# A change to a kernel

A Trainium2 kernel in Tile. Each change is traced through the code before it is run; then its result is given, and at the end why.

## The inputs

From the reference program:

~~~python
D_MODEL = 1024
BATCH = 1
SEQ = 256
DEPTH = 2
CHUNK = 64
Q_BLOCK = 128
MEM_LEN = 256
GMLP_BLOCK = 128
A_GROUPS = 4
A_CH = 128
A_WIDTH = A_GROUPS * A_CH
B_HEADS = 4
B_HEAD_DIM = 128
B_WIDTH = B_HEADS * B_HEAD_DIM
C_HEADS = 4
C_QK_DIM = 64
C_V_DIM = 2 * C_QK_DIM
C_WIDTH = C_HEADS * C_V_DIM
D_GROUPS = 8
D_WIDTH = 512
CONV_W = 3
EVEN_IN = 2 * A_WIDTH + 3 * B_WIDTH + B_HEADS
ODD_IN = 2 * (2 * C_HEADS * C_QK_DIM) + C_WIDTH + 3 * D_WIDTH
EVEN_MIX = A_WIDTH + B_WIDTH
ODD_MIX = C_WIDTH + D_WIDTH
M_HEADS = 4
M_HEAD_DIM = D_MODEL // M_HEADS
D_FF = 2816
N_EXPERTS = 8
TOP_K = 2
D_FF_EXPERT = 3584
REL_BUCKETS = 32
REL_MAX_DIST = 128
EPS = 1e-6
N_EVEN = (DEPTH + 1) // 2
N_ODD = DEPTH // 2
HEAD_DIM = 128
RET_HEADS = D_MODEL // (2 * HEAD_DIM)
RET_DK = HEAD_DIM
RET_DV = HEAD_DIM
HGRN_HEADS = D_MODEL // (2 * HEAD_DIM)
HGRN_DK = HEAD_DIM
HGRN_DV = HEAD_DIM
RET_WIDTH = RET_HEADS * RET_DV
HGRN_WIDTH = HGRN_HEADS * HGRN_DV
RET_QK_W = RET_HEADS * RET_DK
def setup_inputs(seed=0):
    out = dict(first_inputs(seed))
    for name, value in second_inputs(seed + 1).items():
        if name != "x":
            out[name + "_2"] = value
    return out
def setup_inputs(seed=0):
    import zlib
    import numpy as np
    out = dict(_drawn_inputs(seed))
    spreads = {}
    factors = {'norm_mem_q': 3.057,
     'norm_mem_kv': 3.335,
     'diff_lambda_q1': 5.048,
     'ret_norm_w_2': 8.0,
     'hgrn_norm_w_2': 8.0,
     'hgrn_lb_logits_2': 8.0,
     'norm1_w_2': 5.809,
     'norm2_w_2': 6.62,
     'ada_b_2': 3.301,
     'conv_b_2': 34.26,
     'final_norm_w_2': 7.366}
    for name, (base, spread) in spreads.items():
        noise = np.random.default_rng([zlib.crc32(name.encode()), seed]).standard_normal(out[name].shape)
        drawn = base * np.exp(spread * noise) if base else spread * noise
        out[name] = __import__('jax').numpy.asarray(drawn.astype(out[name].dtype))
    for name, factor in factors.items():
        out[name] = (out[name] * factor).astype(out[name].dtype)
    return out
~~~

## The kernel

This version passes the check below. Parts that the changes do not touch are left out, as marked.

~~~python
import math
from contextlib import ExitStack, nullcontext
import numpy as np
import concourse.bass as bass
from concourse import mybir
F32 = mybir.dt.float32
# ... lines 7 to 13 stand in the diff
PSUM = bass.MemoryType.PSUM
DRAM = bass.MemoryType.DRAM
P, S, D = 128, 256, 1024
EPS = 1e-6
DFF = 2816
DFE = 3584
NE = 8
NEG = -1.0e30
# ... lines 22 to 31 stand in the diff
    parts = []
    def put(name, a):
        a = np.asarray(a, np.float32).reshape(P, -1)
        off = sum(q.shape[1] for q in parts)
        _COLS[name] = (off, a.shape[1])
        parts.append(a)
    put("ones", np.ones((P, P)))
    put("ident", np.eye(P))
    put("tri", (i[:, None] <= j2[None, :]))
    put("stri", (i[:, None] < i[None, :]))
    put("cmask", np.where(i[None, :] <= i[:, None], 0.0, NEG))
    put("iota", np.broadcast_to(i[None, :], (P, P)))
    lev = []
    s_, t_ = i[:, None], i[None, :]
    for m in (64, 32, 16, 8, 4, 2, 1):
        base = (t_ // (2 * m)) * (2 * m)
# ... lines 48 to 53 stand in the diff
    put("decay", np.where(rel >= 0, g[None, :, None] ** np.maximum(rel, 0), 0.0))
    inv = (np.float32(10000.0) ** (-np.arange(0, P, 2, dtype=np.float32) / np.float32(P))).astype(np.float32)
    ang = (j2[None, :].astype(np.float32) * inv[:, None]).astype(np.float32).astype(np.float64)
    c, s = np.cos(ang), np.sin(ang)
    put("ropec", np.concatenate([c, c], 0))
    put("ropes", np.concatenate([-s, s], 0))
    put("perm", (i[:, None] == (i[None, :] + 64) % P))
    rb = np.arange(512) - 255
    n = np.abs(rb)
    big = np.minimum(15, 8 + np.floor(np.log(np.maximum(n, 1) / 8.0) / math.log(16.0) * 8.0 + 1e-9))
    bucket = np.where(rb > 0, 16, 0) + np.where(n < 8, n, big).astype(np.int64)
# ... lines 65 to 71 stand in the diff
         'ada_b_2', 'c_2', 'hgrn_lb_logits_2', 'norm1_w_2', 'norm2_w_2', 'ret_norm_w_2', 'hgrn_norm_w_2',
         'conv_w_2', 'conv_b_2', 'final_norm_w_2']
_VOFF = {}
_ROWS = {}
def _layout(inputs):
# ... lines 77 to 82 left out
    rows, off = [], 0
# ... lines 84 to 91 left out
    def k_tiles(a):
        return np.reshape(a, (8, P, -1)).transpose(1, 0, 2)
    row("fw", k_tiles(inputs['even_w_in'][0, :, 2560:2564]))
    row("fb", per_partition(inputs['fox_b_f']))
    row("rw", k_tiles(inputs['router_w'][0]))
    row("rb", np.concatenate([inputs['rel_bias'], np.zeros((P - 32, 4), np.float32)], 0))
    row("lam", np.concatenate([per_partition(inputs['diff_lambda_' + n]) for n in ('q1', 'k1', 'q2', 'k2')], 1))
# ... lines 99 to 105 stand in the diff
        "mem_t": np.ascontiguousarray(np.reshape(inputs['mem'], (S, D)).T),
    }
class _Pair:
    def __init__(self, h, l):
        self.h, self.l = h, l
def block_kernel(tc, cst, *args, tap=None):
    nc = tc.nc
    V, A, T, G = nc.vector, nc.scalar, nc.tensor, nc.gpsimd
# ... lines 114 to 116 left out
    pp = es.enter_context(tc.tile_pool(name="persist", bufs=1))
    sp = es.enter_context(tc.tile_pool(name="small", bufs=2))
    ring = es.enter_context(tc.tile_pool(name="ring", bufs=1))
    ps = es.enter_context(tc.tile_pool(name="psum", bufs=4, space=PSUM))
    _n = [0]
    def nm(s):
        _n[0] += 1
        return f"{s}_{_n[0]}"
    def mmt(shape=(P, 512)):
        return ps.tile(list(shape), F32, tag="mm", name=nm("mm"))
    def att(shape=(P, 512)):
        return ps.tile(list(shape), F32, tag="at", name=nm("at"))
    spare = [None]
    side = [None, 0]
    ahead = {}
    split_ahead = {}
    pin = [None, 0, None]
    def load(key, r0, c0, nk=4, ncol=512, pieces=1, raw=None):
        if spare[0] is None and (key, r0, c0) in ahead:
            return ahead.pop((key, r0, c0))
        if raw is None:
            pool, nraw = (ring, 5) if spare[0] is None else (spare[0], 1)
            raw = pool.tile([P, nk, ncol], F32, tag="raw", name=nm("raw"), bufs=nraw)
        ap = w[key[0]]
        for i_ in key[1:]:
            ap = ap[i_]
        np_ = nk // pieces
        for i_ in range(pieces):
            nc.sync.dma_start(raw[:, i_ * np_:(i_ + 1) * np_, :], ap[r0 + i_ * np_ * P:r0 + (i_ + 1) * np_ * P,
                                                                    c0:c0 + ncol].rearrange("(k p) n -> p k n", p=P))
        return raw
# ... lines 148 to 152 left out
    vt_ = pp.tile([P, nvec], F32, name="vectors")
    rw_ = pp.tile([P, nrow], F32, name="rows")
# ... lines 155 to 166 left out
    def con(name, pool=None, eng=None):
        o, n = _COLS[name]
        if o + n <= ncore:
            return cc[:, o:o + n]
        t = pool.tile([P, n], F32, name="c_" + name, bufs=1)
        (eng or A).dma_start(t, cst[:, o:o + n])
        return t
    def rows(name, t, eng=None):
        o, n = _ROWS[name]
        (eng or nc.sync).dma_start(t, w["rows"][:, o:o + n])
    ident, tri, stri, cmask, iota, ones = (con(k) for k in ("ident", "tri", "stri", "cmask", "iota", "ones"))
# ... lines 178 to 183 left out
        V.tensor_scalar(m, ss, scale, EPS, op0=ALU.mult, op1=ALU.add)
        V.tensor_scalar(b, m.bitcast(I32), 1, None, op0=ALU.logical_shift_right)
# ... lines 186 to 192 left out
    def rsqrt_cols(ss, scale):
# ... lines 194 to 196 left out
        V.tensor_scalar(m, ss, scale, EPS, op0=ALU.mult, op1=ALU.add)
        V.tensor_scalar(b, m.bitcast(I32), 1, None, op0=ALU.logical_shift_right)
# ... lines 199 to 203 left out
        for _ in range(3):
            for t in range(2):
                V.scalar_tensor_tensor(qs[t], ys[t], h[:, t:t + 1], ys[t], op0=ALU.mult, op1=ALU.mult)
            for t in range(2):
                last = V.scalar_tensor_tensor(ys[t], qs[t], 1.5, ys[t], op0=ALU.add, op1=ALU.mult)
        pin[0], pin[2] = last, nc.cur_bb
        return ys
    def split(src, pool, tag, shape=None, bufs=None):
# ... lines 212 to 222 stand in the diff
                p_ = split(load(key, r0 + k * P, c0, 1, ncol), spare[0], "w", bufs=1)
                return p_.h[:, 0, :], p_.l[:, 0, :]
            return one
        if (key, r0, c0) in split_ahead:
            return split_ahead.pop((key, r0, c0))
        parts = []
        raw = load(key, r0, c0, nk, ncol)
        held = pin[0] is not None and pin[1] <= 0 and pin[2] is nc.cur_bb
        hold = tc.issue_after(pin[0].ins) if held else nullcontext()
        pin[1] -= 1
        with hold:
            for j in range(0, nk, 2):
                parts.append(split(raw[:, j:j + 2, :], ring, "w", bufs=5))
        if side[0] is not None:
            side[1] += 1
            if side[1] % 2 == 0:
                side[0](1)
        return lambda k: (parts[k // 2].h[:, k % 2, :], parts[k // 2].l[:, k % 2, :])
# ... lines 241 to 247 stand in the diff
        return [(f, k) for f in range(nf) for k in range(nk)]
    def fm_steps(ap, c0, X, ncol=512):
        nf = ncol // P
        banks = [mmt((P, 2, S)) for _ in range((nf + 1) // 2)]
        for kc in range(2):
            ck = chunk(ap, kc * 512, c0, ncol=ncol)
            todo = orders(nf, 4, kc == 0)
            for i, (f, k) in enumerate(todo):
                lastf = f % 2 == 1 or f == nf - 1
                kk = kc * 4 + k
                wh, wl = ck(k)
# ... lines 259 to 265 left out
    def tm_steps(ap, c0, X, ncol=512):
# ... lines 267 to 322 left out
        def rms(self):
            return rsqrt_cols(self.st[:, 0:2], 1.0 / D)
# ... lines 325 to 331 left out
    def stats_of(src, psf=None):
        return Stats(src, psf or att).all()
    def add_block(b, acc, gate=None):
# ... lines 335 to 342 left out
    def down(key, r0, nk, Y, y0, acc, first, last, gate=None, st=None):
# ... lines 344 to 357 left out
    def outproj(key, Y, order=(0, 1), gate=None):
        acc = [mmt((P, 2, S)) for _ in range(4)]
        st = Stats(x, att)
# ... lines 361 to 363 left out
    def normalise(src, Xt, scale, rb, shift=None):
# ... lines 365 to 379 left out
    def new_X():
        return _Pair(pp.tile([P, 8, S], F32R, tag="xh", name=nm("xh")),
                     pp.tile([P, 8, S], F32R, tag="xl", name=nm("xl")))
    def ybuf(dt=F32R, shape=(P, 8, S)):
        return pp.tile(list(shape), dt, tag="y", name=nm("y"), bufs=2)
    def norm(st, scale, shift=None):
        scale = st.scaled(scale)
        rb = st.rstd()
        pin[1] = 1
        X = normalise(st.src, new_X(), scale, rb, shift)
        st.finish()
        return X
    def lazy_proj(st, ap, c0, scale, shift, dst, post, tile_fns):
        scale = st.scaled(scale)
# ... lines 394 to 404 left out
        pin[1] = 2
# ... lines 406 to 413 left out
        for kc in range(2):
            ck = chunk(ap, kc * 512, c0)
            for f, k in orders(4, 4, kc == 0):
                kk = kc * 4 + k
                wh, wl = ck(k)
                fs = slice(f * P, (f + 1) * P)
                T.matmul(banks[f][:, 0:n], wh[:, fs], xu.h[:, kk, 0:n], start=kk == 0, stop=False)
                T.matmul(banks[f][:, 0:S], wh[:, fs], xu.l[:, kk, 0:S], start=False, stop=False)
                T.matmul(banks[f][:, 0:n], wl[:, fs], xu.h[:, kk, 0:n], start=False, stop=kk == 7)
        for f in range(4):
            if shift is not None:
                V.tensor_reduce(bc[:, f:f + 1], banks[f][:, S:S + 2], AX.X, ALU.add)
            V.tensor_mul(dst[:, f, :], banks[f][:, 0:S], rb)
            post(f, None if bc is None else bc[:, f:f + 1])
# ... lines 428 to 434 stand in the diff
        return pt
    kvs = {}
    def mem_norm(l, pool, mpool, tag):
        memt = mpool.tile([P, 8, S], F32, tag=tag, name=nm("memt"))
        nc.sync.dma_start(memt, w["mem_t"].rearrange("(k p) t -> p k t", p=P))
# ... lines 440 to 442 left out
        kvs["M"] = _Pair(pool.tile([P, 8, S], F32R, tag="mh", name=nm("mh")),
                         pool.tile([P, 8, S], F32R, tag="ml", name=nm("ml")))
        normalise(memt, kvs["M"], vec["norm_mem_kv"][:, l * 8:], kvs["rb"])
    def mem_kv(l, pool):
        M = kvs["M"]
# ... lines 448 to 459 left out
    def mem_attention(l, st, fill, after=None):
        fill(3)
        X = norm(st, vec["norm_mem_q"][:, l * 8:])
# ... lines 463 to 465 left out
        with tc.tile_pool(name=nm("ma"), bufs=2) as mp, tc.tile_pool(name=nm("mb"), bufs=1) as mq:
            for hg in range(2):
# ... lines 468 to 471 left out
                for qt in range(2):
                    lg = att((P, 2, S))
                    for h in range(2):
                        for dk in range(2):
                            T.matmul(lg[:, h, :], q[:, h * 2 + dk, qt * P:(qt + 1) * P],
                                     kT[:, hg * 4 + h * 2 + dk, :],
# ... lines 478 to 484 stand in the diff
                    o = att((P, 2, S))
                    hh = hg * 2 + h
                    for db in range(2):
                        for m in range(2):
                            T.matmul(o[:, db, :], vt[:, m, hh * 256 + db * P:hh * 256 + (db + 1) * P],
# ... lines 490 to 494 left out
    def softmax(lg, pr, nh, bias_fn=None):
# ... lines 496 to 498 left out
        V.tensor_reduce(mx, lg, AX.X, ALU.max, negate=True)
# ... lines 500 to 506 left out
    def even_mixer(st, kvp):
        wi = ("even_w_in", 0)
        Yp = _Pair(None, None)
        with tc.tile_pool(name="em", bufs=1) as ep:
# ... lines 511 to 513 left out
            X = lazy_proj(st, wi, 1536, vec["norm_mix"], None, k, lambda f, bias: None,
# ... lines 515 to 545 left out
            for qt in range(2):
                n = (qt + 1) * P
                pT = ep.tile([P, 2, 4, P], F32, tag="pT", name=nm("pT"))
                sb = ep.tile([P, 4, S], F32, tag="lg", name=nm("lg"))
                for hp in range(2):
# ... lines 551 to 562 left out
                    V.tensor_add(sb[:, hs, qt * P:n], lg[:, :, qt * P:n],
                                 cmask.rearrange("p (o n) -> p o n", o=1).to_broadcast([P, 2, P]))
                def with_cq(mx, qt=qt):
                    full = sp.tile([P, 4], F32, tag="cqf", name=nm("cqf"))
                    V.tensor_add(full, mx, ncq[:, qt, :])
                    V.tensor_sub(full, full, ncq[:, qt, :])
# ... lines 569 to 575 stand in the diff
                    for m in range(qt + 1):
                        T.matmul(o[:, h, :], vv[:, m, h * P:(h + 1) * P], pT[:, m, h, :],
                                 start=(h == 0 and m == 0), stop=(h == 3 and m == qt))
                qs = slice(qt * P, (qt + 1) * P)
                split_into(Yp.h[:, 4:8, qs], Yp.l[:, 4:8, qs], o)
# ... lines 581 to 595 left out
            for t, b in enumerate(proj_tm(wi, 512, X)):
# ... lines 597 to 603 left out
                for g in range(4):
                    gs = slice(g * P, (g + 1) * P)
                    V.scalar_tensor_tensor(v2[:, t, gs], v2[:, t, gs], r[:, g:g + 1], vg[:, gs],
                                           op0=ALU.mult, op1=ALU.mult)
            for t, b in enumerate(proj_tm(wi, 0, X)):
                u2 = ep.tile([P, 512], F32, tag="u2", name=nm("u2"))
                gelu2(b, u2)
                mx = att((P, 4, P))
                for g in range(4):
                    T.matmul(mx[:, g, :], wT[:, g, :], v2[:, t, g * P:(g + 1) * P], start=(g == 0), stop=(g == 3))
# ... lines 614 to 620 stand in the diff
    def ffn(X, wg, wu, wd, act, fp, gate=None, gb0=None):
        acc = [att((P, 2, S)) for _ in range(4)]
        st = Stats(x, mmt)
        pend = None
        nch = (DFF + 511) // 512
        for n in range(nch):
# ... lines 627 to 629 left out
            hid = _Pair(fp.tile([P, 4, S], F32R, tag="hh", name=nm("hh")),
                        fp.tile([P, 4, S], F32R, tag="hl", name=nm("hl")))
            if n > 0 or not gb0:
                gb = proj_fm(wg, n0, X, ncol=nc_)
# ... lines 634 to 647 left out
        t = fp.tile([P, 2, S], F32, tag="th", name=nm("th"))
        A.activation(t, b, AF.Tanh, scale=0.5)
        V.scalar_tensor_tensor(t, t, 1.0, b, op0=ALU.add, op1=ALU.mult)
# ... lines 651 to 668 left out
    def head_rstd(o, half):
# ... lines 670 to 672 left out
        V.tensor_reduce(ss, sq, AX.X, ALU.add)
        r = rsqrt(ss, 4, 1.0 / 128.0)
        if half:
# ... lines 676 to 682 stand in the diff
            A.activation(dh, src, AF.Copy, scale=gain[:, h:h + 1])
            V.scalar_tensor_tensor(dl, src, gain[:, h:h + 1], dh, op0=ALU.mult, op1=ALU.subtract)
    def odd_mixer(st, scr, fill):
        wi = ("odd_w_in", 0)
        fill(3)
        X = norm(st, vec["norm_mix"][:, 8:])
        fill(1)
        Yp = _Pair(None, None)
        with tc.tile_pool(name="om", bufs=1) as ep:
# ... lines 692 to 717 left out
            for qt in range(2):
                n = (qt + 1) * P
                o = att((P, 4, P))
                for hp in range(2):
                    hs = slice(hp * 2, hp * 2 + 2)
                    prs, rss = [], []
                    for mp in range(2):
                        pr = ep.tile([P, 2, S], F32, tag=f"pr{mp}", name=nm("pr"))
# ... lines 726 to 738 left out
                        prs.append(pr)
                        rss.append(rs)
                    V.tensor_scalar(rss[1], rss[1], nlam[:, 0:1], None, op0=ALU.mult)
                    V.tensor_mul(prs[0][:, :, 0:n], prs[0][:, :, 0:n],
                                 rss[0].rearrange("p (h o) -> p h o", o=1).to_broadcast([P, 2, n]))
                    for hh in range(2):
# ... lines 745 to 751 stand in the diff
                        for m in range(qt + 1):
                            T.matmul(o[:, h, :], pT[:, m, hh, :], v[:, m, h * P:(h + 1) * P],
                                     start=(h == 0 and m == 0), stop=(h == 3 and m == qt))
# ... lines 755 to 764 left out
            for i, b in enumerate(proj_fm(wi, 2048, X)):
# ... lines 766 to 774 left out
                split_into(Yp.h[:, 4 + 2 * i:6 + 2 * i, :], Yp.l[:, 4 + 2 * i:6 + 2 * i, :], yc)
            fill(4)
        return outproj(("odd_w_out", 0), Yp, order=(1, 0))
    def moe(st):
        with tc.tile_pool(name="moe", bufs=1) as ep:
            xg = ep.tile([P, 8, S], F32, tag="GT", name="xg")
# ... lines 781 to 787 stand in the diff
                T.matmul(lp[0:NE, 0:S], rwt[:, kk, :], xg[:, kk, :], start=(kk == 0), stop=(kk == 7))
            lgT = ep.tile([NE, S], F32, name="lgT")
            V.tensor_copy(lgT, lp[0:NE, 0:S])
            lt = att()
# ... lines 792 to 799 stand in the diff
                for c in range(2):
                    pt = mmt()
# ... lines 802 to 807 stand in the diff
            for t in range(2):
                V.max(top[:, t, :], lg[:, t, :])
                V.max_index(idx[:, t, :], top[:, t, :], lg[:, t, :])
            V.tensor_copy(idf, idx[:, :, 0:2])
            sel = ep.tile([P, 2, 2, NE], F32, name="sel")
            M = ep.tile([P, 2, NE], F32, name="M")
            for j in range(2):
# ... lines 815 to 866 stand in the diff
                        kk = 2 * kp + a
                        for t in range(2):
                            for i, src in enumerate((xp.h, xp.l)):
                                T.matmul(b[:, a, :], src[:, t, kk * P:(kk + 1) * P],
# ... lines 871 to 886 stand in the diff
                    ck = chunk(ap, kc * 512, c0)
                    for k in range(4):
                        kk = kc * 4 + k
# ... lines 890 to 905 stand in the diff
                        V.scalar_tensor_tensor(yt[:, 1, cs], acc[c], gs, yt[:, 0, cs], op0=ALU.mult, op1=ALU.subtract)
                    for b in range(4):
# ... lines 908 to 920 stand in the diff
                    He = H
                    for n in range(DFE // 512):
                        gb = expert_proj(("moe_w_gate", 0, e), n * 512, He, sl)
                        th = ep.tile([P, 512], F32, tag="th", name=nm("th"), bufs=2)
                        A.activation(th, gb, AF.Tanh, scale=0.5)
# ... lines 926 to 954 stand in the diff
            for kc in range(2):
                raw = load(("ada_w_2", l), kc * 512, n * 512)
                for k in range(4):
                    kk = kc * 4 + k
                    if kk == 0:
                        V.tensor_scalar(acc, raw[:, k, :], cact[:, kk:kk + 1], None, op0=ALU.mult)
# ... lines 961 to 970 left out
        sc = sp.tile([P, 8], F32, tag="modsc", name=nm("modsc"))
        V.scalar_tensor_tensor(sc, cols[:, base + 8:base + 16], 1.0, nvec[:, 0:8], op0=ALU.add, op1=ALU.mult)
        return sc, cols[:, base:base + 8]
    def hybrid_mixer(l, st, cols, lb, omlb, levr, lmask, cpool):
# ... lines 975 to 977 left out
        with tc.tile_pool(name="hm", bufs=1) as ep:
# ... lines 979 to 982 left out
            lft = ep.tile([P, 4, S], F32, name="lft")
# ... lines 984 to 991 left out
            X = lazy_proj(st, wi, 2560, sc, sh, k, keys, (att,) * 4)
            A.activation(LE, LE, AF.Ln, bias=1.0)
            V.tensor_sub(lft, LE[:, 1, :, :], LE[:, 0, :, :])
            V.tensor_add(k, k, LE[:, 0, :, :])
            for h in range(4):
                A.activation(k[:, h, :], k[:, h, :], AF.Exp, scale=-1.0, bias=nbs[h])
# ... lines 998 to 1004 stand in the diff
                A.activation(qi, b, AF.Tanh, scale=0.5)
                V.scalar_tensor_tensor(qi, qi, 1.0, b, op0=ALU.add, op1=ALU.mult)
            for t, b in enumerate(proj_tm(wi, 3072, X)):
                A.activation(v[:, t, :], b, AF.Copy)
            Yp.h, Yp.l = ybuf(), ybuf()
            St = ep.tile([P, 4, 2, P], F32, tag="lft", name="St")
            Sx = ep.tile([P, 4, P], F32, name="Sx")
            G.memset(St, 0.0)
            for h in range(4):
# ... lines 1014 to 1030 left out
                def halves(ap, m):
                    return ap.rearrange("p t (b s m) -> p t b s m", s=2, m=m)[:, :, :, 1, :]
                levels = (64, 32, 16, 8, 4, 2, 1)
                for i0 in (0, 4):
                    ls = range(i0, min(i0 + 4, 7))
                    b = att((P, 4, 2, 64))
                    for i in ls:
                        for t in range(2):
                            T.matmul(b[:, i - i0, t, :], Ee[:, t, i, :], halves(Ee[:, t:t + 1, i, :], levels[i]),
# ... lines 1040 to 1053 stand in the diff
            def normed(o, t, dst):
                r = head_rstd(o, True)
                V.tensor_mul(dst, o, r)
            for t in range(2):
                o = att((P, 4, P))
# ... lines 1059 to 1083 left out
            S0 = ep.tile([P, 4, S], F32, tag="lft", name="S0")
# ... lines 1085 to 1127 left out
            t = fp.tile([P, 2, S], F32, tag="th", name=nm("th"))
# ... lines 1129 to 1146 left out
    V.tensor_scalar(cact, cact, 0.5, None, op0=ALU.mult)
    side[0] = filler([ada(l, cact, adac[l]) for l in range(2)])
    st = Stats(x, att)
    dpool = es.enter_context(tc.tile_pool(name="dscr", bufs=1, space=DRAM))
    with tc.tile_pool(name="kvp", bufs=1) as kvp:
        st = even_mixer(st, kvp)
        if tap: tap("mix0", x)
        st = mem_attention(0, st, filler([mem_kv(0, kvp)]), lambda pool: mem_norm(1, kvp, pool, "memt"))
        if tap: tap("mem0", x)
        fill = filler([mem_kv(1, kvp)])
        with tc.tile_pool(name="ff0", bufs=2) as fp:
            fill(3)
            X = norm(st, vec["norm_ffn"])
# ... lines 1160 to 1163 left out
        st = odd_mixer(st, scr, fill)
        if tap: tap("mix1", x)
        st = mem_attention(1, st, fill)
# ... lines 1167 to 1214 left out
    with tc.tile_pool(name="b2", bufs=1) as bp:
        st = ChainedStats(vec["norm_final"], bp)
# ... lines 1217 to 1231 left out
        V.tensor_sub(lb[:, 4:8], lb[:, 4:8], e[:, 0, :])
        V.tensor_scalar(omlb, lb, -1.0, 1.0, op0=ALU.mult, op1=ALU.add)
# ... lines 1234 to 1241 stand in the diff
            if tap: tap(f"hyb{l}", x)
            with tc.tile_pool(name=nm("cf"), bufs=2) as fp:
                sc, sh = modulation(adac[l], vec["norm2_w_2"][:, l * 8:], 24)
                zt = fp.tile([P, 4, S], F32, name=nm("zt"), bufs=1)
                X = lazy_proj(st, ("w_gate_2", l), 0, sc, sh, zt,
                              lambda f, bias: A.activation(zt[:, f, :], zt[:, f, :], AF.Identity, bias=bias),
                              (att, att, mmt, mmt))
                st = ffn(X, ("w_gate_2", l), ("w_val_2", l), ("w_down_2", l), conv_silu2(l), fp,
                         gate=adac[l][:, 40:48], gb0=[zt[:, 0:2, :], zt[:, 2:4, :]])
            if tap: tap(f"cffn{l}", x)
    od = out.rearrange("(k p) t -> p k t", p=P)
    final_norm(st, "final_norm_w_2", lambda b: nc.sync.dma_start(od[:, 2 * b:2 * b + 2, :], x[:, 2 * b:2 * b + 2, :]))
    es.close()
# ... lines 1255 to 1261 stand in the diff
    import concourse.bacc as _bacc
    import concourse.tile as _tile
# ... lines 1264 to 1266 left out
    given = {n: _np.ascontiguousarray(a) for n, a in inputs.items()}
# ... lines 1268 to 1271 left out
    args = [nc.dram_tensor(n, a.shape, _mybir.dt.from_np(a.dtype), kind="ExternalInput").ap()
            for n, a in arrays.items()]
    args.append(nc.dram_tensor("out_0_dram", (D, S), F32, kind="ExternalOutput").ap())
# ... lines 1275 to 1279 left out
~~~

## The check

Each version is built for the chip and then run in the instruction-level simulator with its race detector on. The run must end, and the outputs must be finite and agree with the reference within bounds. A version can fail by a data race, a semaphore race, a deadlock, NaN or inf, wrong values, a read of memory that it has not written, or a refusal by the build. The simulator fills memory that was never written with NaN and refuses most reads of bytes that still belong to an earlier tile. Tile gives a tile its slot at its first write; tiles of one tag take their slots in the order in which the code first writes them, while other ready work may be reordered; a deadlock over slots is found when the kernel is built.

## Change 1, to the kernel above

~~~diff
--- before.py
+++ after.py
@@ -7,7 +7,6 @@
 F32R = mybir.dt.float32r
 I32 = mybir.dt.int32
 U32 = mybir.dt.uint32
-U8 = mybir.dt.uint8
 AF = mybir.ActivationFunctionType
 ALU = mybir.AluOpType
 AX = mybir.AxisListType
@@ -22,10 +21,6 @@
 LAM_INIT = 0.8 - 0.6 * math.exp(-0.3)
 GELU_C = math.sqrt(2.0 / math.pi)
 _COLS = {}
-def _level_masks():
-    j, i = np.arange(P)[:, None], np.arange(P)[None, :]
-    msk = [(j // (2 * m) == i // (2 * m)) & ((j // m) % 2 == 0) & ((i // m) % 2 == 1) for m in (64, 32, 16, 8, 4, 2, 1)]
-    return np.ascontiguousarray(np.concatenate(msk + [j == i], 1).astype(np.uint8))
 def _constants():
     i = np.arange(P)
     j2 = np.arange(S)
@@ -48,6 +43,11 @@
         bd = base + m - 1
         right = t_ > bd
         lev.append(np.where(right, (s_ > bd) & (s_ <= t_), (s_ > t_) & (s_ <= bd)))
+    lmask = []
+    for m in (64, 32, 16, 8, 4, 2, 1):
+        right = i[(i // m) % 2 == 1][None, :]
+        lmask.append((i[:, None] // (2 * m) == right // (2 * m)) & ((i[:, None] // m) % 2 == 0))
+    put("lmask", np.concatenate(lmask + [i[:, None] == i[None, :]], 1))
     put("lev", np.stack(lev + [s_ > t_] + lev[4:] + [s_ <= t_], 1))
     g = 1.0 - 2.0 ** (-5.0 - np.arange(4, dtype=np.float64))
     rel = j2[None, None, :] - i[:, None, None]
@@ -65,7 +65,6 @@
     put("bucket", (i[:, None] == bucket[None, :]))
     return np.ascontiguousarray(np.concatenate(parts, 1))
 _CONST = _constants()
-_LEVEL_MASKS = _level_masks()
 def _columns(a):
     return np.ascontiguousarray(np.reshape(a, (-1, P)).T)
 _VECS = ['norm_mix', 'norm_mem_kv', 'norm_mem_q', 'norm_ffn', 'norm_final', 'gmlp_b_s', 'conv_w', 'diff_subln_gain',
@@ -99,7 +98,6 @@
     row("ws", inputs['gmlp_w_s'][0].transpose(2, 0, 1))
     row("vg", per_partition(inputs['gmlp_v_gain']))
     return {
-        "level_masks": _LEVEL_MASKS,
         "vectors": np.ascontiguousarray(np.concatenate(cols, 1)),
         "rows": np.ascontiguousarray(np.concatenate(rows, 1)),
         "x_t": np.ascontiguousarray(np.reshape(inputs['x'], (S, D)).T),
@@ -212,11 +210,12 @@
         shape = list(shape or src.shape)
         h = pool.tile(shape, F32R, tag=tag + "h", name=nm(tag + "h"), bufs=bufs)
         l = pool.tile(shape, F32R, tag=tag + "l", name=nm(tag + "l"), bufs=bufs)
-        split_into(h, l, src)
-        return _Pair(h, l)
+        p_ = _Pair(h, l)
+        p_.made = split_into(h, l, src)
+        return p_
     def split_into(h, l, src):
         A.activation(h, src, AF.Copy)
-        V.tensor_sub(l, src, h)
+        return V.tensor_sub(l, src, h)
     def chunk(key, r0, c0, nk=4, ncol=512):
         if spare[0] is not None:
             def one(k):
@@ -241,7 +240,7 @@
     def mm3(o, sh, sl, mh, ml, start, stop):
         T.matmul(o, sh, mh, start=start, stop=False)
         T.matmul(o, sh, ml, start=False, stop=False)
-        T.matmul(o, sl, mh, start=False, stop=stop)
+        return T.matmul(o, sl, mh, start=False, stop=stop)
     def orders(nf, nk, by_half):
         if by_half:
             return [(f, k + kk) for k in range(0, nk, 2) for f in range(nf) for kk in range(min(2, nk - k))]
@@ -428,7 +427,7 @@
         X = normalise(st.src, new_X(), scale, rb, shift)
         st.finish()
         return X
-    def ptranspose(srcs, dst):
+    def ptranspose(srcs):
         pt = att()
         for i, s_ in enumerate(srcs):
             T.transpose(pt[:, i * P:(i + 1) * P], s_, ident)
@@ -478,7 +477,7 @@
                                      start=(h == 0 and dk == 0), stop=(h == 1 and dk == 1))
                     pr = mp.tile([P, 2, S], F32, tag="pr", name=nm("pr"))
                     softmax(lg, pr, 2)
-                    pt = ptranspose([pr[:, h, m * P:(m + 1) * P] for h in range(2) for m in range(2)], None)
+                    pt = ptranspose([pr[:, h, m * P:(m + 1) * P] for h in range(2) for m in range(2)])
                     V.tensor_copy(pT[:, :, :, qt * P:(qt + 1) * P],
                                   pt.rearrange("p (h m q) -> p h m q", h=2, m=2))
                 for h in range(2):
@@ -569,7 +568,7 @@
                     return full
                 softmax(sb[:, :, 0:n], sb[:, :, 0:n], 4, with_cq)
                 for m in range(qt + 1):
-                    pt = ptranspose([sb[:, h, m * P:(m + 1) * P] for h in range(4)], None)
+                    pt = ptranspose([sb[:, h, m * P:(m + 1) * P] for h in range(4)])
                     (A.copy if m else V.tensor_copy)(pT[:, m, :, :], pt.rearrange("p (h q) -> p h q", h=4))
                 o = att((P, 4, P))
                 for h in range(4):
@@ -614,7 +613,7 @@
                 for g in range(4):
                     V.scalar_tensor_tensor(u2[:, g * P:(g + 1) * P], mx[:, g, :], hb[:, g:g + 1],
                                            u2[:, g * P:(g + 1) * P], op0=ALU.add, op1=ALU.mult)
-                pt = ptranspose([u2[:, g * P:(g + 1) * P] for g in range(4)], None)
+                pt = ptranspose([u2[:, g * P:(g + 1) * P] for g in range(4)])
                 split_into(Yp.h[:, 0:4, t * P:(t + 1) * P], Yp.l[:, 0:4, t * P:(t + 1) * P],
                            pt.rearrange("p (g q) -> p g q", g=4))
         return outproj(("even_w_out", 0), Yp, order=(1, 0))
@@ -676,7 +675,7 @@
             V.tensor_scalar(r, r, 0.5, None, op0=ALU.mult)
         return r.rearrange("p (h o) -> p h o", o=1).to_broadcast([P, 4, P])
     def heads_to_features(o, Yp, h0, t, gain):
-        pt = ptranspose([o[:, h, :] for h in range(4)], None)
+        pt = ptranspose([o[:, h, :] for h in range(4)])
         for h in range(4):
             src = pt[:, h * P:(h + 1) * P]
             dh, dl = Yp.h[:, h0 + h, t * P:(t + 1) * P], Yp.l[:, h0 + h, t * P:(t + 1) * P]
@@ -745,7 +744,7 @@
                         V.scalar_tensor_tensor(prs[0][:, hh, 0:n], prs[1][:, hh, 0:n], rss[1][:, hh:hh + 1],
                                                prs[0][:, hh, 0:n], op0=ALU.mult, op1=ALU.add)
                     pT = ep.tile([P, 2, 2, P], F32, tag="pT", name=nm("pT"))
-                    pt = ptranspose([prs[0][:, hh, m * P:(m + 1) * P] for m in range(qt + 1) for hh in range(2)], None)
+                    pt = ptranspose([prs[0][:, hh, m * P:(m + 1) * P] for m in range(qt + 1) for hh in range(2)])
                     A.copy(pT[:, 0:qt + 1, :, :], pt[:, 0:2 * n].rearrange("p (m h q) -> p m h q", h=2, q=P))
                     for hh in range(2):
                         h = hp * 2 + hh
@@ -781,7 +780,6 @@
             scale = vec["norm_ffn"][:, 8:]
             for kk in range(8):
                 A.activation(xg[:, kk, :], x[:, kk, :], AF.Copy, scale=scale[:, kk:kk + 1])
-            r = st.rms()
             rwt = row["rw"].rearrange("p (k n) -> p k n", k=8)
             lp = att()
             for kk in range(8):
@@ -792,8 +790,7 @@
             for t in range(2):
                 T.transpose(lt[:, t * NE:(t + 1) * NE], lgT[:, t * P:(t + 1) * P], ident[0:NE, 0:NE])
             lg = ep.tile([P, 2, NE], F32, name="lg")
-            for t in range(2):
-                V.tensor_scalar(lg[:, t, :], lt[:, t * NE:(t + 1) * NE], r[t], None, op0=ALU.mult)
+            V.tensor_copy(lg, lt[:, 0:2 * NE].rearrange("p (t e) -> p t e", t=2))
             xp = _Pair(ybuf(F32R, (P, 2, D)), ep.tile([P, 2, D], F32R, name="xsl"))
             pts = []
             for t in range(2):
@@ -802,6 +799,9 @@
                     for k in range(4):
                         T.transpose(pt[:, k * P:(k + 1) * P], xg[:, c * 4 + k, t * P:(t + 1) * P], ident)
                     pts.append((t, slice(c * 512, (c + 1) * 512), pt))
+            r = st.rms()
+            for t, cs, pt in pts:
+                A.activation(xp.h[:, t, cs], pt, AF.Copy, scale=r[t])
             top = ep.tile([P, 2, 8], F32, name="top")
             idx = ep.tile([P, 2, 8], U32, name="idx")
             idf = ep.tile([P, 2, 2], F32, name="idf")
@@ -815,52 +815,45 @@
                 V.tensor_tensor(sel[:, :, j, :], iota[:, 0:NE].rearrange("p (o n) -> p o n", o=1).to_broadcast([P, 2, NE]),
                                 idf[:, :, j:j + 1].to_broadcast([P, 2, NE]), op=ALU.is_equal)
             V.tensor_add(M, sel[:, :, 0, :], sel[:, :, 1, :])
-            cq = att()
-            T.matmul(cq[:, 0:NE], ones, M[:, 0, :], start=True, stop=False)
-            T.matmul(cq[:, 0:NE], ones, M[:, 1, :], start=False, stop=True)
-            most = ep.tile([P, 1], F32, name="most")
-            mosti = ep.tile([P, 1], I32, name="mosti")
-            V.tensor_reduce(most, cq[:, 0:NE], AX.X, ALU.max)
-            V.tensor_copy(mosti, most)
-            load_most = nc.values_load(mosti[0:1, 0:1], min_val=0, max_val=S,
-                                       skip_runtime_bounds_check_because="a count of at most 256 tokens")
             pq = att()
             T.matmul(pq[:, 0:NE], stri, M[:, 0, :], start=True, stop=False)
             T.matmul(pq[:, NE:2 * NE], ones, M[:, 0, :], start=False, stop=False)
             T.matmul(pq[:, NE:2 * NE], stri, M[:, 1, :], start=False, stop=True)
             pos = ep.tile([P, 2, NE], F32, name="pos")
-            V.tensor_copy(pos, pq[:, 0:2 * NE].rearrange("p (t e) -> p t e", t=2))
-            for t, cs, pt in pts:
-                A.activation(xp.h[:, t, cs], pt, AF.Copy, scale=r[t])
-                V.scalar_tensor_tensor(xp.l[:, t, cs], pt, r[t], xp.h[:, t, cs], op0=ALU.mult, op1=ALU.subtract)
-            ge = ep.tile([P, 2, 2], F32, name="ge")
+            pin[0] = V.tensor_copy(pos, pq[:, 0:2 * NE].rearrange("p (t e) -> p t e", t=2))
+            pin[1], pin[2] = 1, nc.cur_bb
             C = ep.tile([P, 2, NE], F32, name="C")
-            V.tensor_sub(ge[:, :, 1], top[:, :, 1], top[:, :, 0])
-            A.activation(ge[:, :, 1], ge[:, :, 1], AF.Exp)
-            V.tensor_scalar(ge[:, :, 0], ge[:, :, 1], 1.0, None, op0=ALU.add)
-            V.reciprocal(ge[:, :, 0], ge[:, :, 0])
-            V.tensor_mul(ge[:, :, 1], ge[:, :, 1], ge[:, :, 0])
-            for t in range(2):
-                V.tensor_scalar(C[:, t, :], sel[:, t, 0, :], ge[:, t, 0:1], None, op0=ALU.mult)
-                V.scalar_tensor_tensor(C[:, t, :], sel[:, t, 1, :], ge[:, t, 1:2], C[:, t, :],
-                                       op0=ALU.mult, op1=ALU.add)
-            state = {}
+            def gate_values(r):
+                ge = ep.tile([P, 2, 2], F32, name="ge")
+                for t in range(2):
+                    V.tensor_scalar(ge[:, t, 1:2], top[:, t, 1:2], top[:, t, 0:1], r[t], op0=ALU.subtract, op1=ALU.mult)
+                A.activation(ge[:, :, 1], ge[:, :, 1], AF.Exp)
+                V.tensor_scalar(ge[:, :, 0], ge[:, :, 1], 1.0, None, op0=ALU.add)
+                V.reciprocal(ge[:, :, 0], ge[:, :, 0])
+                V.tensor_mul(ge[:, :, 1], ge[:, :, 1], ge[:, :, 0])
+                for t in range(2):
+                    V.tensor_scalar(C[:, t, :], sel[:, t, 0, :], ge[:, t, 0:1], None, op0=ALU.mult)
+                    V.scalar_tensor_tensor(C[:, t, :], sel[:, t, 1, :], ge[:, t, 1:2], C[:, t, :],
+                                           op0=ALU.mult, op1=ALU.add)
             def places(base):
-                state["Gm"] = ep.tile([P, 2, NE, P], F32R, tag="Gm", name=nm("Gm"))
-                state["GT"] = ep.tile([P, NE, S], F32R, tag="GT", name=nm("GT"))
-                state["gs"] = ep.tile([P, NE], F32, tag="gs", name=nm("gs"))
-                state["pos"] = pos
+                sd = {"Gm": ep.tile([P, 2, NE, P], F32R, tag="Gm", name=nm("Gm")),
+                      "gs": ep.tile([P, NE], F32, name=nm("gs")), "pos": pos}
+                sd["GT"] = ep.tile([P, NE, S], F32R, tag="GT", name=nm("GT"))
                 if base:
-                    state["pos"] = ep.tile([P, 2, NE], F32, name="pos2")
-                    V.tensor_scalar(state["pos"], pos, float(base), None, op0=ALU.subtract)
-            def gather(pr):
-                Gm, GT, ps_ = state["Gm"], state["GT"], state["pos"]
+                    sd["pos"] = ep.tile([P, 2, NE], F32, name="pos2")
+                    V.tensor_scalar(sd["pos"], pos, float(base), None, op0=ALU.subtract)
+                return sd
+            def gather(sd, pr):
+                Gm, ps_ = sd["Gm"], sd["pos"]
                 for e in (2 * pr, 2 * pr + 1):
                     for t in range(2):
                         V.tensor_scalar(Gm[:, t, e, :], iota, ps_[:, t, e:e + 1], M[:, t, e:e + 1],
                                         op0=ALU.is_equal, op1=ALU.mult)
-                H = new_X() if pr % 2 and spare[0] is None else _Pair(ep.tile([P, 8, S], F32R, tag="Hh", name=nm("Hh")),
-                                                 ep.tile([P, 8, S], F32R, tag="Hl", name=nm("Hl")))
+                while pts:
+                    t, cs, pt = pts.pop(0)
+                    V.scalar_tensor_tensor(xp.l[:, t, cs], pt, r[t], xp.h[:, t, cs], op0=ALU.mult, op1=ALU.subtract)
+                H = new_X() if pr % 2 else _Pair(
+                    ep.tile([P, 8, S], F32R, tag="Hh", name=nm("Hh")), ep.tile([P, 8, S], F32R, tag="Hl", name=nm("Hl")))
                 for kp in range(4):
                     b = att((P, 2, S))
                     for a in range(2):
@@ -871,16 +864,18 @@
                                          Gm[:, t, 2 * pr:2 * pr + 2, :],
                                          start=(a == 0 and t == 0 and i == 0), stop=(a == 1 and t == 1 and i == 1))
                     split_into(H.h[:, 2 * kp:2 * kp + 2, :], H.l[:, 2 * kp:2 * kp + 2, :], b)
-                pt = ptranspose([Gm[:, t, 2 * pr + i, :].bitcast(F32) for i in range(2) for t in range(2)], None)
-                A.activation(GT[:, 2 * pr:2 * pr + 2, :], pt.rearrange("p (i t) -> p i t", i=2), AF.Copy)
+                return H
+            def scatter_maps(sd, pr):
+                Gm = sd["Gm"]
+                pt = ptranspose([Gm[:, t, 2 * pr + i, :].bitcast(F32) for i in range(2) for t in range(2)])
+                A.activation(sd["GT"][:, 2 * pr:2 * pr + 2, :], pt.rearrange("p (i t) -> p i t", i=2), AF.Copy)
                 gb = att()
                 for i in range(2):
                     e = 2 * pr + i
                     for t in range(2):
                         T.matmul(gb[:, i:i + 1], Gm[:, t, e, :].bitcast(F32), C[:, t, e:e + 1],
                                  start=(i == 0 and t == 0), stop=(i == 1 and t == 1))
-                V.tensor_copy(state["gs"][:, 2 * pr:2 * pr + 2], gb[:, 0:2])
-                return H
+                V.tensor_copy(sd["gs"][:, 2 * pr:2 * pr + 2], gb[:, 0:2])
             def expert_proj(ap, c0, H, sl):
                 b = mmt()
                 for kc in range(2):
@@ -890,16 +885,16 @@
                         wh, wl = ck(k)
                         mm3(b, H.h[:, kk, sl], H.l[:, kk, sl], wh, wl, kk == 0, kk == 7)
                 return b
-            def expert_down(e, n, hid, acc):
+            def expert_down(sd, e, n, hid, acc):
                 last = n == DFE // 512 - 1
                 for c in range(2):
                     ck = chunk(("moe_w_down", 0, e), n * 512, c * 512)
                     for f in range(4):
                         wh, wl = ck(f)
-                        mm3(acc[c], hid.h[:, f, :], hid.l[:, f, :], wh, wl, n == 0 and f == 0, last and f == 3)
+                        done = mm3(acc[c], hid.h[:, f, :], hid.l[:, f, :], wh, wl, n == 0 and f == 0, last and f == 3)
                 if last:
                     yt = ybuf(F32R, (P, 2, D))
-                    GT, gs = state["GT"], state["gs"][:, e:e + 1]
+                    GT, gs = sd["GT"][:, e, :], sd["gs"][:, e:e + 1]
                     for c in range(2):
                         cs = slice(c * 512, (c + 1) * 512)
                         A.activation(yt[:, 0, cs], acc[c], AF.Copy, scale=gs)
@@ -908,13 +903,12 @@
                         o = mmt((P, 2, S))
                         for a in range(2):
                             ds = slice((2 * b + a) * P, (2 * b + a + 1) * P)
-                            T.matmul(o[:, a, :], yt[:, 0, ds], GT[:, e, :], start=(a == 0), stop=False)
-                            T.matmul(o[:, a, :], yt[:, 1, ds], GT[:, e, :], start=False, stop=(a == 1))
+                            T.matmul(o[:, a, :], yt[:, 0, ds], GT, start=(a == 0), stop=False)
+                            T.matmul(o[:, a, :], yt[:, 1, ds], GT, start=False, stop=(a == 1))
                         add_block(b, o)
-            def round_(base):
-                places(base)
+                return done
+            def round_(sd, H):
                 pend = None
-                H = gather(0)
                 for e in range(NE):
                     acc = [att() for _ in range(2)]
                     sl = slice((e % 2) * P, (e % 2 + 1) * P)
@@ -926,29 +920,47 @@
                         V.scalar_tensor_tensor(th, th, 1.0, gb, op0=ALU.add, op1=ALU.mult)
                         ub = expert_proj(("moe_w_up", 0, e), n * 512, He, sl)
                         V.scalar_tensor_tensor(th, th, 0.5, ub, op0=ALU.mult, op1=ALU.mult)
-                        pt = ptranspose([th[:, f * P:(f + 1) * P] for f in range(4)], None)
+                        pt = ptranspose([th[:, f * P:(f + 1) * P] for f in range(4)])
                         hid = split(pt.rearrange("p (f s) -> p f s", f=4), ep, "hid", bufs=2)
                         if pend is not None:
                             expert_down(*pend)
-                        pend = (e, n, hid, acc)
-                        if e % 2 == 1 and n == (3 if spare[0] is None else DFE // 512 - 1) and e < NE - 1:
-                            H = gather(e // 2 + 1)
+                        pend = (sd, e, n, hid, acc)
+                        if e % 2 == 1 and n == 3 and e < NE - 1:
+                            H = gather(sd, e // 2 + 1)
+                            scatter_maps(sd, e // 2 + 1)
                 expert_down(*pend)
-            wg0, wu0 = ("moe_w_gate", 0, 0), ("moe_w_up", 0, 0)
+            held = ((("moe_w_up", 0, 0), 512, 512, "xh"), (("moe_w_down", 0, 0), 0, 0, "xl"),
+                    (("moe_w_down", 0, 0), 0, 512, "y"))
+            sd = places(0)
+            H = gather(sd, 0)
+            gate_values(r)
+            scatter_maps(sd, 0)
+            cq = att()
+            for t in range(2):
+                T.matmul(cq[:, 0:NE], ones, M[:, t, :], start=(t == 0), stop=(t == 1))
+            most = ep.tile([P, 1], F32, name="most")
+            mosti = ep.tile([P, 1], I32, name="mosti")
+            V.tensor_reduce(most, cq[:, 0:NE], AX.X, ALU.max)
+            V.tensor_copy(mosti, most)
+            load_most = nc.values_load(mosti[0:1, 0:1], min_val=0, max_val=S,
+                                       skip_runtime_bounds_check_because="a count of at most 256 tokens")
+            for key, r0, c0, tag in held:
+                raw = pp.tile([P, 4, 512], F32, tag=tag, name=nm("held"), bufs=2 if tag == "y" else None)
+                ahead[(key, r0, c0)] = load(key, r0, c0, raw=raw)
+            round_(sd, H)
             for r0 in (0, 512):
-                split_ahead[(wg0, r0, 0)] = chunk(wg0, r0, 0)
-            held = {(wu0, 512, 0): "xh", (wg0, 512, 512): "xl"}
-            for key, r0, c0 in ((wu0, 0, 0), (wu0, 512, 0), (wg0, 0, 512), (wg0, 512, 512), (wu0, 0, 512),
-                                (wu0, 512, 512), (("moe_w_down", 0, 0), 0, 0)):
-                tag = held.get((key, r0, c0))
-                raw = pp.tile([P, 4, 512], F32, tag=tag, name=nm("held")) if tag else None
-                ahead[(key, r0, c0)] = load(key, r0, c0, raw=raw)
+                split_ahead[(("w_in_2", 0), r0, 2560)] = chunk(("w_in_2", 0), r0, 2560)
+            for c0 in (2048, 3072):
+                for r0 in (0, 512):
+                    ahead[(("w_in_2", 0), r0, c0)] = load(("w_in_2", 0), r0, c0)
             with tc.If(load_most > P):
                 with tc.tile_pool(name="ring2", bufs=1) as r2:
                     spare[0] = r2
-                    round_(P)
+                    sd = places(P)
+                    H = gather(sd, 0)
+                    scatter_maps(sd, 0)
+                    round_(sd, H)
                     spare[0] = None
-            round_(0)
     def ada(l, cact, cols):
         for n in range(12):
             acc = sp.tile([P, 512], F32, tag="adaa", name=nm("adaa"), bufs=1)
@@ -998,7 +1010,7 @@
                 V.tensor_scalar(k[:, h, :], k[:, h, :], omlb[:, l * 4 + h:l * 4 + h + 1], 0.5,
                                 op0=ALU.mult, op1=ALU.mult)
             for t in range(2):
-                pt = ptranspose([lft[:, h, t * P:(t + 1) * P] for h in range(4)], None)
+                pt = ptranspose([lft[:, h, t * P:(t + 1) * P] for h in range(4)])
                 split_into(lf.h[:, t, :, :], lf.l[:, t, :, :], pt.rearrange("p (h d) -> p h d", h=4))
             for i, b in enumerate(proj_fm(wi, 2048, X)):
                 qi = q[:, 2 * i:2 * i + 2, :]
@@ -1040,14 +1052,14 @@
                                      start=(i == i0 and t == 0), stop=(i == ls[-1] and t == 1))
                     for i in ls:
                         m = levels[i]
-                        mk = halves(lmask[:, i * P:(i + 1) * P].rearrange("p (t n) -> p t n", t=1), m)
+                        mk = lmask[:, i * 64:(i + 1) * 64].rearrange("p (t b m) -> p t b m", t=1, m=m)
                         V.copy_predicated(halves(St[:, h, :, :], m), mk.to_broadcast([P, 2, 64 // m, m]),
                                           b[:, i - i0, :, :].rearrange("p t (b m) -> p t b m", m=m))
                 b = att((P, 4, P))
                 for t in range(2):
                     T.matmul(b[:, t, :], k2[:, t, :], q2[:, t, :], start=(t == 0), stop=False)
                 T.matmul(b[:, 2, :], Ee[:, 0, 7, :], Ee[:, 1, 7, :], start=False, stop=True)
-                mk = lmask[:, 7 * P:8 * P].rearrange("p (o n) -> p o n", o=1)
+                mk = lmask[:, 448:576].rearrange("p (o n) -> p o n", o=1)
                 V.copy_predicated(St[:, h, :, :], mk.to_broadcast([P, 2, P]), b[:, 0:2, :])
                 A.copy(Sx[:, h, :], b[:, 2, :])
             ho = ep.tile([P, 2, 4, P], F32, name="ho")
@@ -1234,8 +1246,7 @@
         levr = bp.tile([P, 1536], F32R, name="levr")
         o = _COLS["lev"][0]
         G.dma_start(levr, cst[:, o:o + 1536].bitcast(F32R))
-        lmask = bp.tile([P, 8 * P], U8, name="lmask")
-        G.dma_start(lmask, w["level_masks"])
+        lmask = con("lmask", bp, G).bitcast(U32)
         cpool = tuple(con(n, bp, G) for n in ("ropec", "ropes", "perm", "decay"))
         for l in range(2):
             st = hybrid_mixer(l, st, adac[l], lb, omlb, levr, lmask, cpool)
@@ -1255,7 +1266,7 @@
 _LARGE = ['even_w_in', 'even_w_out', 'odd_w_in', 'odd_w_out', 'mem_w_q', 'mem_w_kv', 'mem_w_o', 'ffn_w_gate',
           'ffn_w_up', 'ffn_w_down', 'moe_w_gate', 'moe_w_up', 'moe_w_down', 'w_in_2', 'w_out_2', 'ada_w_2',
           'w_gate_2', 'w_val_2', 'w_down_2']
-_LAID = ['level_masks', 'vectors', 'rows', 'x_t', 'mem_t']
+_LAID = ['vectors', 'rows', 'x_t', 'mem_t']
 _ARGS = _LAID + _LARGE
 def kernel(**inputs):
     import numpy as _np
~~~

### Trace

1. Hunks in order.
 - `U8`, `_level_masks`, the `level_masks` input and its `_LAID` entry go. `put("lmask", ...)` enters the constants before `lev`: 7·64+128 = 576 fp32 columns.
 - `split` keeps `p_.made`; `split_into` and `mm3` return instructions; `ptranspose` loses its unused `dst`.
 - MoE router: `r = st.rms()` moves after the `xg` transposes, `lg` stays unscaled, and `xp.h` and `xp.l` are written at different places.
 - `pin` is set on the `pos` copy; the gates move into `gate_values`.
 - `places` returns a dict; `gather` and `scatter_maps` are separated; H alternates between Hh/Hl and xh/xl in both rounds.
 - Held loads use pp tags xh, xl and y. Round 0 runs before the `If`; `w_in_2` weights are prefetched before the `If`.
 - The hybrid mask becomes `con("lmask", bp, G).bitcast(U32)` with 64-column slices.

2. Mask contents. For m=64, `right` is 64..127; the mask is true for j in 0..63. The old mask restricted to s=1 columns gives the same. For m=1, `right` is 1,3,...,127, and column b is true at j=2b. `halves` selects s=1 from "(b s m)", so its order is b then m, the increasing order of `right`. The slice `i * 64:(i + 1) * 64` viewed as "(t b m)" with t=1 has shape [P,1,64/m,m], broadcast to [P,2,64/m,m]. The last slice is 448:576, 128 columns of identity. Shapes and values agree.

3. Mask dtype and source. fp32 1.0 viewed as U32 is 0x3f800000, nonzero, and 0.0 is zero, so the predicate holds where wanted. `copy_predicated` reads the mask in SBUF and `b` in PSUM: one PSUM tensor input, as the Trainium skill's PSUM page allows. `con` either returns a slice of `cc` or loads a bp tile through G; the definition of `ncore` is left out, but either branch delivers these 576 columns. `lev` moves by 576, and `o = _COLS["lev"][0]` is recomputed; its 12·128 = 1536 columns are unchanged. Growth is 2304−1024 = 1280 bytes in bp, or 2304 in persist; the total cannot be formed from the printed lines.

4. Removed input. Is `level_masks` still read anywhere printed? Its only reader was `G.dma_start(lmask, w["level_masks"])`, removed. The dict and `_LAID` both drop it, so names and arrays stay aligned.

5. Router without scale. `rsqrt` gives a positive r per token, so `V.max` and `V.max_index` over `lg` choose the same experts. The gate argument becomes (top1−top0)·r through `tensor_scalar` with op0 subtract and op1 mult, both scalars fp32 [P,1]; the Trainium skill's vector page requires two pointer scalars to share a dtype, which holds. `V.tensor_copy(lg, lt[:, 0:2 * NE]...)` fills both token halves.

6. PSUM around the later `rms`. `st` comes from `outproj`, `Stats(x, att)`, so its statistics bank has tag "at". It now stays live while `lp` and `lt` are written: three of four at banks. The four `pt` tiles of transposes fill all four mm banks. Does something need a fifth mm bank before `pts` is drained? `pq`, the gather banks, `scatter_maps` and `cq` all use `att`. `while pts:` in the first gather performs the final read of each, before the first `expert_proj` in `round_`. No cycle.

7. Operand order in the first gather. `xp.h` is written right after `r`; `xp.l` is written in the `while pts` loop, before the matmuls that read `(xp.h, xp.l)`. `M` and `pos` precede. In later gathers `pts` is empty. `r` is a closure name assigned before the call, and `t, cs, pt` are local to `gather`. `C` is written by `gate_values(r)` before `scatter_maps(sd, 0)` reads it. All written before read.

8. Tag GT, one slot: `xg` first, then `sd["GT"]`. The last `xg` reads are the transposes, before the `activation` into GT. `gs` carries a unique name and no tag, like `xsl` or `lgT`, and each `places` gives its own small tile. Second-round Gm and GT come after round 0's final reads, because `round_(sd, H)` including its last `expert_down(*pend)` is written first.

9. Held tiles. Each [P,4,512] fp32 is 8192 bytes, equal to [P,8,S] fp32 and [P,2,D]. xh and xl hold earlier X tiles already consumed. Of tag y's two slots, `xp.h` keeps one through both rounds and held takes the other. Consumption: up at r0=512, c0=512 occurs at e=0, n=1; down (0,0) and (0,512) occur in `expert_down` for e=0, n=0. The first `new_X()` is at e=1, n=3, and the first `yt` at e=0, n=6, both later. The keys equal those that `chunk` passes to `load`: `(("moe_w_down", 0, 0), n*512, c*512)`. They are popped and the slots return.

10. H alternation, first trip: e=0 and 1 use Hh. At e=1, n=3, `H = gather(sd, 1)` writes xh/xl, while `He` keeps the old pair for n=4..6. At e=3, n=3 pair 2 returns to Hh, whose last readers were e=1's. At e=5, n=3 pair 3 writes xh, last read at e=3. At e=7 the condition `e < NE - 1` stops. In the `If` the same sequence runs, and no held tile remains in xh or xl by then.

11. att in the round: two for `acc`, one for `pt` of hid, one for gather or gb. `acc` of e+1 is first written only in its own `expert_down`, after e's last `expert_down`. At e=1, n=3 gather needs b banks in turn beside two accumulators, then pt and gb. Four suffice.

12. Prefetch across the `If`. After round 0, two chunks of (`w_in_2`, 2560) leave four split pairs in a five-slot "w" ring; four raw loads hold four of five raw slots. Inside the `If`, `spare[0]` sends loads and splits to ring2, and the spare branch of `load` skips `ahead`, so the full ring is not used there. Does `ada` get stuck? `side[0](999)` drains it before `moe(st)`, so its `load` needs no raw slot here; round 0 alone makes 336 chunks.

13. Consumers. `lazy_proj(st, wi, 2560, ...)` takes the split pairs with r0 0 and 512, then `proj_fm(wi, 2048, X)` and `proj_tm(wi, 3072, X)` take the raws, in load order. The line setting `wi` in `hybrid_mixer` is left out, as are the lines between the MoE and it. A chunk there that needs two split pairs at once would find only one free slot; none is printed. Between `St` and these projections no other chunk is printed.

14. `pin`. `V.tensor_copy(pos...)` is in the same block; `pin[1] = 1` lets the first chunk go free, and later DVE splits wait behind an instruction that precedes them and needs none of them. In the `If` the spare branch returns before `pin` is consulted, and afterwards `pin[2] is nc.cur_bb` guards the edge.

15. Register and order of rounds. `mosti` is written by DVE before `values_load`; the value is compared after round 0, which writes no `mosti`. Round two subtracts P from `pos`, reads `C`, `M` and `xp`, all still live in ep. `add_block` sums contributions, so the exchanged order changes only rounding. `cq` sums `M` over t with the same start and stop flags.

16. Weighing. No printed line yields a fault. The riskiest access is the prefetched `w_in_2` ring content held over the `If`; `if spare[0] is None and (key, r0, c0) in ahead` and the order 2560, 2048, 3072 close it as far as printed. The remaining risk is a slot deadlock from unseen lines between the two blocks, and then SBUF space. The forecast is a pass.

Verdict before the run: it passes the check (chance of passing: 80 in 100).

### Result

The version passed the check.

## Why change 1 passed

A near version deadlocked:

~~~text
DeadlockException: Deadlock detected!
Tile modsc_8404_35228 (needed by I-35229, InstTensorScalarPtr from kernel.py::1008) is waiting for a slot of tag 'modsc' of pool 'small' (bufs=2); all of that tag's slots are held by modsc_7888_31313, modsc_8162_33565.
Tile hidh_3124_15845 (needed by I-15617, BassTileConditionalBlock from kernel.py::970) is waiting for a slot of tag 'hidh' of pool 'moe' (bufs=2); only 1 of that tag's slots is held (by hidh_3031_15525), but this control-flow block can't start until as many are free as its body uses.
[cut]
~~~

From that version to this one (the hunks that bear on the fault; 15 others are left out):

~~~diff
--- before.py
+++ after.py
@@ -930,13 +908,11 @@
                         add_block(b, o)
                 return done
-            def round_(sd, H, between=None):
+            def round_(sd, H):
                 pend = None
-                main = spare[0] is None
-                last = DFE // 512 - 1
                 for e in range(NE):
                     acc = [att() for _ in range(2)]
                     sl = slice((e % 2) * P, (e % 2 + 1) * P)
                     He = H
-                    for n in range(last + 1):
+                    for n in range(DFE // 512):
                         gb = expert_proj(("moe_w_gate", 0, e), n * 512, He, sl)
                         th = ep.tile([P, 512], F32, tag="th", name=nm("th"), bufs=2)
@@ -945,35 +921,13 @@
                         ub = expert_proj(("moe_w_up", 0, e), n * 512, He, sl)
                         V.scalar_tensor_tensor(th, th, 0.5, ub, op0=ALU.mult, op1=ALU.mult)
-                        pt = ptranspose([th[:, f * P:(f + 1) * P] for f in range(4)], bank())
+                        pt = ptranspose([th[:, f * P:(f + 1) * P] for f in range(4)])
                         hid = split(pt.rearrange("p (f s) -> p f s", f=4), ep, "hid", bufs=2)
                         if pend is not None:
-                            done = expert_down(*pend)
+                            expert_down(*pend)
                         pend = (sd, e, n, hid, acc)
-                        if not main:
-                            expert_down(*pend)
-                            pend = None
-                        if e % 2 == 1 and n == (3 if main else last) and e < NE - 1:
+                        if e % 2 == 1 and n == 3 and e < NE - 1:
                             H = gather(sd, e // 2 + 1)
                             scatter_maps(sd, e // 2 + 1)
-                        if between is not None and (e, n) == (NE - 1, 3):
-                            between(n, done, hid.made)
-                if pend is not None:
-                    expert_down(*pend)
-            def overflow(n, after_pe, after_dve):
-                load_most = busiest(after_pe, after_dve)
-                wg, wu, wd = (("moe_w_" + k, 0, NE - 1) for k in ("gate", "up", "down"))
-                c0 = (n + 1) * 512
-                for r0 in (0, 512):
-                    split_ahead[(wg, r0, c0)] = chunk(wg, r0, c0)
-                for key, r0, c in ((wu, 0, c0), (wu, 512, c0), (wd, n * 512, 0), (wd, n * 512, 512), (wg, 0, c0 + 512)):
-                    ahead[(key, r0, c)] = load(key, r0, c)
-                with tc.If(load_most > P):
-                    with tc.tile_pool(name="ring2", bufs=1) as r2:
-                        spare[0] = r2
-                        sd = places(P)
-                        H = gather(sd, 0)
-                        scatter_maps(sd, 0)
-                        round_(sd, H)
-                        spare[0] = None
+                expert_down(*pend)
             held = ((("moe_w_up", 0, 0), 512, 512, "xh"), (("moe_w_down", 0, 0), 0, 0, "xl"),
                     (("moe_w_down", 0, 0), 0, 512, "y"))
@@ -982,8 +936,30 @@
             gate_values(r)
             scatter_maps(sd, 0)
+            cq = att()
+            for t in range(2):
+                T.matmul(cq[:, 0:NE], ones, M[:, t, :], start=(t == 0), stop=(t == 1))
+            most = ep.tile([P, 1], F32, name="most")
+            mosti = ep.tile([P, 1], I32, name="mosti")
+            V.tensor_reduce(most, cq[:, 0:NE], AX.X, ALU.max)
+            V.tensor_copy(mosti, most)
+            load_most = nc.values_load(mosti[0:1, 0:1], min_val=0, max_val=S,
+                                       skip_runtime_bounds_check_because="a count of at most 256 tokens")
             for key, r0, c0, tag in held:
                 raw = pp.tile([P, 4, 512], F32, tag=tag, name=nm("held"), bufs=2 if tag == "y" else None)
                 ahead[(key, r0, c0)] = load(key, r0, c0, raw=raw)
-            round_(sd, H, overflow)
+            round_(sd, H)
+            for r0 in (0, 512):
+                split_ahead[(("w_in_2", 0), r0, 2560)] = chunk(("w_in_2", 0), r0, 2560)
+            for c0 in (2048, 3072):
+                for r0 in (0, 512):
+                    ahead[(("w_in_2", 0), r0, c0)] = load(("w_in_2", 0), r0, c0)
+            with tc.If(load_most > P):
+                with tc.tile_pool(name="ring2", bufs=1) as r2:
+                    spare[0] = r2
+                    sd = places(P)
+                    H = gather(sd, 0)
+                    scatter_maps(sd, 0)
+                    round_(sd, H)
+                    spare[0] = None
     def ada(l, cact, cols):
         for n in range(12):
~~~

The place most easily broken is the conditional block's demand for slots. The message states the rule: a control-flow block "can't start until as many are free as its body uses". `hid` is split into the MoE pool with `bufs=2`, and `round_` inside the `If` uses that tag.

The near version called `between(n, done, hid.made)` at `(NE - 1, 3)`, inside round 0, just after `pend = (sd, e, n, hid, acc)`. The reader of that `hid`, `expert_down(*pend)`, stood in the next trip, after the block. So one `hidh` slot stayed held by `hidh_3031_15525`, likely that pending tile; the block needed both; and the release was written behind the block. The `modsc` wait is likely a consequence further down, its holders' readers stuck behind the same block.

This version ends `round_` with `expert_down(*pend)` and only then opens `with tc.If(load_most > P)`. Nothing of `hid` is pending there. What is prefetched over the block sits in the `raw` and `w` tags of `ring`, and `spare[0] = r2` sends the body's weights to `ring2`, so the body asks for none of those slots.

On a chip. No chip run of this version is shown, and a pass in the simulator leaves that open.

The trace in hindsight. Step 15 is false in one detail: it has `xp` still live in ep, but only `xp.l` is an ep tile; `xp.h` comes from `ybuf` and keeps a slot of tag y in pp, as step 9 says. It is live in round two all the same, so the conclusion stands. Recounted: 576 mask columns; 6·7·8 = 336 chunks; four split pairs and four raws of five slots each.

Step 8 came nearest, citing "including its last `expert_down(*pend)` is written first", but applied it only to Gm and GT. The trace did not count the `hid` slots the block needs, which is the demand that broke the near version; step 16 named the prefetched ring instead, a real risk that step 12 closes.

Steps 3, 6 and 13 rested partly on left-out lines (`ncore`, the source of `st`, the start of `hybrid_mixer`). The passing result settles their space and slot doubts for the checker.

To carry over. When a conditional block is moved into or past a software-pipelined loop, list the tiles still awaiting a reader at that point, and check that each tag the block's body uses has as many free slots as the body takes.
